# A change to a kernel

A Trainium2 kernel in raw Bass. Each change is traced through the code before it is run; then its result is given, and at the end why.

## The inputs

From the reference program:

~~~python
D_MODEL = 1024
BATCH = 1
SEQ = 256
DEPTH = 2
GRID_W = 64
CTX_LEN = 256
HEAD_DIM = 64
BLOCK = 128
WINDOW = 128
ROPE_BASE = 10000.0
NORM_EPS = 1e-6
NEG_INF = -1e30
N_BRANCH = 4
BRANCH_WIDTH = 256
RW_HEADS = 4
RW_WIDTH = RW_HEADS * HEAD_DIM
RW_DECAY_LORA = 64
RW_AAA_LORA = 64
RW_MV_LORA = 32
RW_GATE_LORA = 128
RW_GN_EPS = 64e-5
SW_HEADS = 4
SW_KV_HEADS = 2
MLA_HEADS = 4
MLA_NOPE = 64
MLA_ROPE = 32
MLA_V = 64
MLA_Q_RANK = 256
MLA_KV_RANK = 128
GA_HEADS = 4
GA_KV_HEADS = 2
D_FF = 3584
N_EXPERTS = 8
TOP_K = 2
D_FF_EXPERT = 3584
MOE_BLOCK = 128
IN_WIDTHS = (4 * RW_WIDTH,
             SW_HEADS * HEAD_DIM, SW_KV_HEADS * HEAD_DIM, SW_KV_HEADS * HEAD_DIM,
             MLA_Q_RANK, MLA_KV_RANK, MLA_ROPE,
             GA_HEADS * HEAD_DIM, GA_KV_HEADS * HEAD_DIM, GA_KV_HEADS * HEAD_DIM,
             N_BRANCH * D_MODEL)
kernel_name = 'hybrid_flow_backbone'
~~~

The reference program's inputs, by name, type and shape:

~~~text
x: float32 [1, 256, 1024]
c: float32 [1, 1024]
ctx: float32 [1, 256, 1024]
c_ctx: float32 [1024]
w_mod: float32 [2, 1024, 6144]
b_mod: float32 [2, 6144]
norm1: float32 [2, 1024]
norm2: float32 [2, 1024]
w_in: float32 [2, 1024, 6560]
w_branch: float32 [2, 4, 256, 1024]
w_out: float32 [2, 1024, 1024]
rw_mu: float32 [2, 2, 1024]
rw_w0: float32 [2, 2, 256]
rw_w1: float32 [2, 2, 256, 64]
rw_w2: float32 [2, 2, 64, 256]
rw_a0: float32 [2, 2, 256]
rw_a1: float32 [2, 2, 256, 64]
rw_a2: float32 [2, 2, 64, 256]
rw_v0: float32 [1, 256]
rw_v1: float32 [1, 256, 32]
rw_v2: float32 [1, 32, 256]
rw_g1: float32 [2, 256, 128]
rw_g2: float32 [2, 128, 256]
rw_k_k: float32 [2, 256]
rw_k_a: float32 [2, 256]
rw_r_k: float32 [2, 256]
rw_ln_w: float32 [2, 256]
rw_ln_b: float32 [2, 256]
sw_sink: float32 [2, 4]
mla_q_norm: float32 [2, 256]
mla_w_uq: float32 [2, 256, 384]
mla_kv_norm: float32 [2, 128]
mla_w_ukv: float32 [2, 128, 512]
ga_q_norm: float32 [2, 64]
ga_k_norm: float32 [2, 64]
ffn_w1: float32 [1, 1024, 3584]
ffn_w3: float32 [1, 1024, 3584]
ffn_w2: float32 [1, 3584, 1024]
moe_router: float32 [1, 1024, 8]
moe_w1: float32 [1, 8, 1024, 3584]
moe_w3: float32 [1, 8, 1024, 3584]
moe_w2: float32 [1, 8, 3584, 1024]
final_norm: float32 [1024]
~~~

## The kernel

This version passes the check below. Parts that the changes do not touch are left out, as marked.

~~~python
import numpy as np
import concourse.bass as bass
from concourse import mybir
from contextlib import ExitStack
P = 128
D = 1024
KD = D // P
CTX = 256
LAT = 256
TOK = CTX + LAT
DEPTH = 2
UW = 2048
UC = UW // KD
RING = 4
# ... lines 15 to 27 left out
MOD_UNITS = 6 * D // UC
# ... lines 29 to 34 left out
for _name, _w in (("c", 8), ("cc", 8), ("b_mod", 96), ("norm1", 16), ("norm2", 16), ("final", 8), ("mu", 32),
                  ("w0", 8), ("a0", 8), ("v0", 2), ("k_k", 4), ("k_a", 4), ("r_k", 4), ("ln_w", 4), ("ln_b", 4),
                  ("mla_q", 4), ("mla_kv", 2), ("ga_q", 2), ("ga_k", 2), ("sink", 8), ("eps", 1), ("eps_kk", 1),
# ... lines 38 to 47 left out
NSM = _n
CN = {}
# ... lines 50 to 54 left out
    CN[_name] = _n
    _n += _w
NCN = _n
FIRST_CN = CN["ident"]
PROJ_UNITS, MERGE_UNITS, OUT_UNITS = 10, 20, 4
# ... lines 60 to 66 stand in the diff
NORM_MOD_TILES = ((0, 4, 16), (30, 34))
# ... lines 68 to 77 stand in the diff
                    for at, mods, rest in zip(ATTENTION_IN, ATTENTION_MODS,
                                              (MERGE_UNITS + OUT_UNITS + FFN_IN_UNITS + FFN_OUT_UNITS,
                                               MERGE_UNITS + OUT_UNITS)))
assert LAYER_UNITS[1][-1] == DENSE_UNITS - 1
HALVES = [(u, b) for units in LAYER_UNITS for u in units for b in range(2)]
LAYER_END = (2 * len(LAYER_UNITS[0]), len(HALVES))
LAYER_START = (0, LAYER_END[0])
ATT_AT, GATE_AT = 8, 2 * PROJ_UNITS
OUT_AT = GATE_AT + 2 * MERGE_UNITS
# ... lines 87 to 93 stand in the diff
KK_, G_, KS_, TMP_ = 0, 2, 4, 6
TH_, AH_, GH_, VH_ = 16, 17, 18, 19
LW_, Q_, A_, KDIR_ = 20, 22, 24, 26
HATS_ = 28
Y_, VT_ = 18, 14
# ... lines 99 to 105 left out
ROWS = 43
LOGIT_ROWS = ROWS
MT, SG, MTMP = 20, 30, 38
NSQ, NR = {"n1": 16, "n2": 30, "final": 30}, {"n1": 24, "n2": 38, "final": 38}
IN_ORDER = (6, 7, 2, 3, 4, 5, 0, 1)
# ... lines 111 to 116 left out
        rows, cols = key
        return self.ap[rows, cols.start - CTX:cols.stop - CTX]
class Book:
    def __init__(self, known):
        self.known, self.marks, self.count, self.known_next = known, {}, {}, {}
    def tick(self, sem, *step):
        self.count[sem.name] = self.count.get(sem.name, 0) + 1
        self.marks[step] = (sem.name, self.count[sem.name])
        return sem, 1
    def same(self, step, other):
        self.marks[other] = self.marks[step]
    def again(self, sem):
        self.count[sem.name] = 0
    def reached(self, sem):
        return self.count.get(sem.name, 0)
def backbone(nc, wstream, small, vecs, consts, router, xin, out, known):
# ... lines 133 to 135 left out
    with ctx:
        def sb(name, shape, dt=F32):
            return ctx.enter_context(nc.sbuf_tensor(name, shape, dt))
        def sem(name):
            return ctx.enter_context(nc.semaphore(name))
        ring = sb("ring", [P, RING, UW])
        high_at = nc.sbuf_base
        ring_at = high_at - 4 * RING * UW
        sb("weights_high_room", [P, 4, HALF])
        xT = sb("xT", [P, KD, TOK])
        hT_at = nc.sbuf_base
        hT = sb("hT", [P, KD, TOK])
# ... lines 148 to 150 left out
        sm = sb("sm", [P, NSM])
        vec = sb("vec", [P, NVEC])
        cn = sb("cn", [P, NCN])
        csil = sb("csil", [P, KD, 32])
        modT = sb("modT", [P, DEPTH, 48, 2])
# ... lines 156 to 166 left out
        nm = sb("nm", [P, 4])
        dn = sb("dn", [P, 4])
        es = sb("es", [P, 4])
        rs = sb("rs", [P, 4])
        bank = [ctx.enter_context(nc.psum_tensor(f"bank{i}", [P, TOK], F32)) for i in range(8)]
        unit_loaded = [sem(f"unit_loaded{i}") for i in range(RING)]
        moe_loaded = [sem(f"moe_loaded{i}") for i in range(MOE_RING)]
        unit_used = sem("unit_used")
# ... lines 175 to 180 stand in the diff
        pooled = sem("pooled")
        tick = book.tick
        by_name = {s.name: s for s in (unit_used, products, vectors, scalars, pooled)}
        def done(*step):
            name, value = book.known.get(step, ("products", 1))
            return by_name[name], value
        def T(i, n=1):
            return arena[:, i, :] if n == 1 else arena[:, i:i + n, :]
        def V(name, i=0, n=1):
            return vec[:, VEC[name] + i:VEC[name] + i + n]
        def C(name, n=128, at=0):
            return cn[:, CN[name] + at:CN[name] + at + n]
        def S(name, at=0, n=128):
            return sm[:, SM[name] + at:SM[name] + at + n]
# ... lines 195 to 256 left out
        router_w = sb("router_w", [P, KD, 32])
# ... lines 258 to 272 left out
        wh = part("weights_high", [P, 4, HALF], high_at)
        ring_low = part("weights_low", [P, RING, UW], ring_at)
        more = T(25, 12).rearrange("p a b -> p (a b)").rearrange("p (s w) -> p s w", s=MOE_RING - RING)
        more_low = part("more_weights_low", [P, MOE_RING - RING, UW], tile_at(25))
        def split_tiles(name, i, n=KD):
            return part(name, [P, n, TOK], tile_at(i))
        h_low = part("h_low", [P, KD, TOK], hT_at)
        h_parts = {"rwkv": (split_tiles("h_high_rwkv", 28), split_tiles("h_low_rwkv", 36)),
                   "attention": (split_tiles("h_high_attention", 28), split_tiles("h_low_attention", 36)),
                   "gates": (split_tiles("h_high_gates", 8), h_low),
                   "ffn": (split_tiles("h_high_ffn", 30), h_low)}
        y_high = (split_tiles("y_high0", 16, 4), split_tiles("y_high1", 40, 4))
        y_low = split_tiles("y_low", 0)
        m_high, m_low = split_tiles("m_high", 8), split_tiles("m_low", MT)
# ... lines 287 to 292 stand in the diff
            s = q % MOE_RING
            return (ring[:, s, :], ring_low[:, s, :]) if s < RING else (more[:, s - RING, :], more_low[:, s - RING, :])
        more_high = part("more_weights_high", [P, UW], tile_at(37))
        def moe_high(q):
            a = q % AHEAD
# ... lines 298 to 307 left out
        ys = part("y_rows_high", [P, D], tile_at(21))
        yl = part("y_rows_low", [P, D], tile_at(41))
# ... lines 310 to 312 left out
        e_products, e_scalars, e_vectors = sem("e_products"), sem("e_scalars"), sem("e_vectors")
        moe_used = sem("moe_used")
# ... lines 315 to 317 left out
        def in_pass(i, *step):
            name, value = book.known.get(step, ("e_products", 1))
            s = by_name[name]
            return s, (i + 1) * per_pass(s) + value
        block = ctx.enter_context(nc.Block())
# ... lines 323 to 331 stand in the diff
            norm_mods_at = {LAYER_UNITS[0][OUT_AT // 2] + RING: (0, done("branch product", 0, 31)),
                            LAYER_UNITS[0][DOWN_AT // 2] + RING: (1, done("w3", 0, FT - 1))}
            for u in range(RING, DENSE_UNITS):
                if u in norm_mods_at:
                    part_, room_free = norm_mods_at[u]
                    sp.wait_ge(*room_free)
                    for i, t in enumerate(NORM_MOD_TILES[part_]):
                        sp.dma_start(norm_mod_room(t), wstream[NORM_MOD_AT + part_ * len(NORM_MODS[0]) + i])\
                            .then_inc(norm_mods_loaded, 16)
                sp.wait_ge(unit_used, u - RING + 1)
# ... lines 342 to 347 stand in the diff
                else:
                    sp.wait_ge(*done("root", ("n2", 1)))
                sp.dma_start(moe_slot(s)[0], wstream[DENSE_UNITS + s]).then_inc(moe_loaded[s], 16)
            with sp.Fori(1, EXPERTS * MOE_UNITS // MOE_RING) as i:
                for s in range(MOE_RING):
                    sp.wait_ge(moe_used, MOE_RING * i + (MOE_UNITS + s - MOE_RING + 1))
                    sp.dma_start(moe_slot(s)[0], wstream[MOE_RING * i + (DENSE_UNITS + s)]).then_inc(moe_loaded[s], 16)
            sp.wait_ge(*done("over"))
            again = sp.value_load(over_i[0:1, 0:1], min_val=0, max_val=3)
            def load(first, j, q):
                s = q % MOE_RING
                sp.wait_ge(moe_used, j * MOE_UNITS + ((EXPERTS + 1) * MOE_UNITS + q - MOE_RING + 1))
                sp.dma_start(moe_slot(s)[0], wstream[first + q]).then_inc(moe_loaded[s], 16)
            def first_unit(j):
                e = sp.value_load(over_i[0:1, bass.ds(j + 1, 1)], min_val=0, max_val=EXPERTS - 1)
                return sp.snap(e * MOE_UNITS + DENSE_UNITS)
# ... lines 364 to 366 left out
            with sp.If(again > 0):
                with sp.Fori(0, again) as j:
# ... lines 369 to 374 left out
            for k in (0, KD // 2):
                sp.wait_ge(*done("final", k + KD // 2 - 1))
                sp.dma_start(out[:, k:k + KD // 2, :], hT[:, k:k + KD // 2, CTX:TOK]).then_inc(out_stored, 16)
            sp.wait_ge(out_stored, 32)
        @block.tensor
        def _(pe):
# ... lines 381 to 387 left out
            def next_half():
# ... lines 389 to 392 left out
                return j, wh[:, j % 4, :], ring_low[:, u % RING, cols]
# ... lines 394 to 397 left out
            def project(o, w, stage, l, cols, width=P):
                high, low = h_parts[stage]
                for k in range(KD):
                    pe.wait_ge(*done("h low", stage, l, k))
# ... lines 402 to 404 left out
            def mod_row(l, m, b):
                u = MOD_AT[l, m]
                pe.wait_ge(unit_loaded[u % RING], 16 * (u // RING + 1))
                mod_row_of(ring[:, u % RING, :], b).then_inc(*tick(unit_used, "mod row product", l, m))
            def norm_mod_row(part_, i):
                (l, m), b = NORM_MODS[part_][i], norm_mods(part_)[1][i]
                pe.wait_ge(norm_mods_loaded, 16 * (len(NORM_MODS[0]) * (1 + part_) - part_))
                mod_row_of(norm_mod_room(NORM_MOD_TILES[part_][i]), b).then_inc(*tick(products, "mod row product", l, m))
            def norm_mod_turns(part_):
                for i, (l, m) in norm_mods(part_)[0]:
                    mod_turn(l, m, i, norm_mods(part_)[1][i])
            def mod_row_of(w, b):
                for k in range(KD):
                    for c in range(2):
                        g = 2 * (k % 2) + c
                        at = k * UC + c * P
                        ins = mm(bank[b][32 * g:32 * g + 32, 0:P], csil[:, k, :], w[:, at:at + P], k < 2, k >= KD - 2)
                return ins
            def mod_turn(l, m, half, b):
# ... lines 424 to 442 stand in the diff
                    ins = mm(bank[b][:, cols], C("ones"), T(NSQ[tag[0]] + k)[:, cols], k == 0, k == KD - 1)
                if KD - 1 in some:
                    ins.then_inc(*tick(products, "mean square", tag))
            def mean_square_of_sum(tag, cols, b):
                pe.wait_ge(*done("square added", tag, KD - 2))
                mm(bank[b][:, cols], C("ones"), T(NSQ[tag[0]])[:, cols], True, False)
# ... lines 449 to 455 stand in the diff
                    pe.wait_ge(*done("h low", stage, l, k))
                    at = slice(k * P, (k + 1) * P)
                    for b, (j, *w) in enumerate(halves):
# ... lines 459 to 470 stand in the diff
                        half_done(project(bank[i % 4][:], w, "rwkv", l, slice(0, TOK)), j, "f product", l, t)
                    if i == 2:
                        inner(l)
                    if i == 3:
                        direction(l, 0)
# ... lines 476 to 482 left out
            def inner(l):
                pe.wait_ge(small_loaded, 16 * (l + 1))
                pe.wait_ge(const_loaded, 32)
                for k in range(2):
                    pe.wait_ge(*done("shift", l, 6 + k))
                for n, name in enumerate(("w1", "a1", "g1") + (("v1",) if l else ())):
# ... lines 489 to 502 left out
            def second_decays(l):
                half_rows = slice(HD, 2 * HD)
                for j in range(2):
                    pe.wait_ge(*done("f0", l, IN_ORDER[4 + j]))
# ... lines 507 to 514 left out
            def kk_sums(l):
                for j in range(2):
                    pe.wait_ge(*done("decay", l, 0, j))
                    pe.wait_ge(*done("kk square", l, j))
# ... lines 519 to 675 left out
            def solve(l, n):
# ... lines 677 to 684 left out
                pe.wait_ge(*done("masked D", l, n))
# ... lines 686 to 690 left out
                else:
                    second_rates(l)
                    for i in (6, 7):
                        pe.wait_ge(*done("f0", l, IN_ORDER[i]))
# ... lines 695 to 761 left out
            def attention_in(l):
# ... lines 763 to 772 left out
                def head_var(j):
                    pe.wait_ge(*done("y square", l, j))
# ... lines 775 to 781 left out
                def norm_sum(n):
                    name, tiles, width = norm_jobs[n]
                    cols = slice(key_only(l, name), TOK)
                    pe.wait_ge(*(done("y root", l, n) if n < 2 else done("k taken", l, n - 2)))
                    for i in range(len(tiles)):
                        pe.wait_ge(*done("prep square", l, n, i))
# ... lines 788 to 790 left out
                def q_up(h):
                    pe.wait_ge(*(done("branch a", l, h) if h < 2 else done("prep root", l, h - 2)))
# ... lines 793 to 807 left out
                def rotate(n):
# ... lines 809 to 817 left out
                    else:
                        pe.wait_ge(*(done("prep root", l, n + 1) if n else done("k taken", l, 3)))
# ... lines 820 to 823 left out
                both = []
# ... lines 825 to 880 left out
            def attention(l):
# ... lines 882 to 937 left out
                for n in range(steps_of(l)):
                    if n < len(pairs):
                        scores(n)
                    for i, m in enumerate(mods_at(l, n)):
                        if m:
                            pe.wait_ge(*done("mod", *mods[m - 1]))
# ... lines 944 to 959 left out
            def merge(l):
                cols = slice(lo(l), TOK)
                last = len(pairs_of(l)) - 1
                for cp in range(4):
# ... lines 964 to 967 left out
                    both = [next_half() for _ in range(2)]
# ... lines 969 to 1009 left out
            def dense_ffn(l):
                pe.wait_ge(*done("mod", *NORM_MODS[0][-1]))
# ... lines 1012 to 1049 left out
            pe.wait_ge(const_loaded, 16)
# ... lines 1051 to 1066 left out
            pe.wait_ge(router_loaded, 16)
# ... lines 1068 to 1197 left out
        def _(act):
            act.dma_start(cn[:, 0:FIRST_CN], consts[:, 0:FIRST_CN]).then_inc(const_loaded, 16)
            def f(o, i, func, **kw):
                return nc.scalar.activation(o, i, func, **kw)
            def own():
                act.wait_ge(scalars, book.reached(scalars))
            def root(o, i, scale, eps, *step):
                f(o, i, ACT.Sqrt, scale=scale, bias=eps).then_inc(*tick(scalars, *step))
            def square(tag, k, cols):
                f(T(NSQ[tag[0]] + k)[:, cols], xT[:, k, cols], ACT.Square).then_inc(*tick(scalars, "square", tag, k))
            def rms_root(tag, cols, b):
                act.wait_ge(*done("mean square", tag))
                root(T(NR[tag[0]])[:, cols], bank[b][:, cols], 1.0 / D, V("eps"), "root", tag)
# ... lines 1211 to 1222 left out
            def h_high(stage, l, k, cols):
                high, _ = h_parts[stage]
                f(high[:, k, cols], hT[:, k, cols], ACT.Copy).then_inc(*tick(scalars, "h high", stage, l, k))
            def modulate(l, which, cols_of, stage=None, some=range(KD)):
                for k in some:
                    act.wait_ge(*done("x scaled", (f"n{which}", l), k))
                    act.wait_ge(*done("gains", l, which - 1, k // 2))
                    act.wait_ge(*done("mod", l, EARLY_MODS // 2 + k // 2 if which == 1 else MOD_UNITS - 1))
                    for n, (cols, s) in enumerate(cols_of):
                        ins = f(hT[:, k, cols], hT[:, k, cols], ACT.Identity, scale=gain[:, l, which - 1, k, s:s + 1],
                                bias=modT[:, l, (which - 1) * 24 + k, s:s + 1])
                    ins.then_inc(*tick(scalars, "h", l, which, k))
                    if stage and k > some[0] + 1:
                        act.wait_ge(*done("h", l, which, k - 1))
                        h_high(stage, l, k - 1, slice(0, TOK))
                    if stage and k == some[0]:
                        act.wait_ge(*done("h", l, which, k))
                        h_high(stage, l, k, slice(0, TOK))
                if stage:
                    act.wait_ge(*done("h", l, which, some[-1]))
                    h_high(stage, l, some[-1], slice(0, TOK))
            split = [0]
            def weights_high(upto):
                while split[0] < upto:
                    j = split[0]
                    split[0] += 1
                    u, cols = half_at(j)
                    act.wait_ge(unit_loaded[u % RING], 16 * (u // RING + 1))
                    if j >= 4:
                        act.wait_ge(*done("used", j - 4))
                    f(wh[:, j % 4, :], ring[:, u % RING, cols], ACT.Copy).then_inc(*tick(scalars, "weights high", j))
            act.wait_ge(vec_loaded, 16)
            f(csil[:, :, 0:2], V("c", 0, 16).rearrange("p (s k) -> p k s", s=2), ACT.Silu).then_inc(*tick(scalars, "silu c"))
            def mod_row(l, m, half, b):
                act.wait_ge(*done("mod row product", l, m))
                f(T(ROWS)[:, half * P:(half + 1) * P], bank[b][:, 0:P], ACT.Copy).then_inc(*tick(scalars, "mod row", l, m))
            def mod_bias(l, m, b):
                act.wait_ge(*done("mod product", l, m))
                for c in range(2):
                    ins = f(modT[:, l, 2 * m + c, :], bank[b][:, UC + 2 * c:UC + 2 * c + 2], ACT.Identity,
                            bias=V("b_mod", 48 * l + 2 * m + c))
                ins.then_inc(*tick(scalars, "mod", l, m))
            def take_norm_mods(part_):
                for i, (l, m) in norm_mods(part_)[0]:
                    mod_row(l, m, i, norm_mods(part_)[1][i])
# ... lines 1268 to 1292 stand in the diff
            for l in range(DEPTH):
                at, end = LAYER_START[l], LAYER_END[l]
                if l == 1:
                    squares(("n1", l), slice(0, TOK), (0, 2), 0, at, KD - 1)
                    take_norm_mods(1)
                    modulate(l, 1, both, "rwkv")
                weights_high(at + 4)
                act.wait_ge(*done("shift weights", l))
                def inner():
                    for n, (name, func, dst) in enumerate((("w1", ACT.Tanh, TH_), ("a1", ACT.Copy, AH_),
# ... lines 1303 to 1306 left out
                def decays(d):
                    for j in range(2):
                        act.wait_ge(*done("decay product", l, d, j))
                        f(X(d, LW_, j), bank[j if d else 4 + j][:], ACT.Sigmoid, bias=V("w0", l * 4 + d * 2 + j))\
                            .then_inc(*tick(scalars, "decay", l, d, j))
                def rates(d):
                    for j in range(2):
                        act.wait_ge(*done("rate product", l, d, j))
                        f(X(d, A_, j), bank[6 + j][:], ACT.Sigmoid, bias=V("a0", l * 4 + d * 2 + j))\
# ... lines 1316 to 1339 left out
                def gates_up():
# ... lines 1341 to 1343 left out
                    if l:
                        for j, tile in enumerate((GH_, VH_)):
                            act.wait_ge(*done("v product", l, j))
                            f(T(tile), bank[4 + j][:], ACT.Sigmoid, bias=V("v0", j)).then_inc(*tick(scalars, "v gate", l, j))
                for i, t in enumerate(IN_ORDER):
                    act.wait_ge(*done("f product", l, t))
                    if i in RAW_BEFORE:
                        act.wait_ge(*done("shift", l, IN_ORDER[RAW_BEFORE[i]]))
# ... lines 1352 to 1442 left out
                for j in range(2):
                    act.wait_ge(*done("y centred", l, j))
                    f(T(TMP_ + j)[:, cols], T(Y_ + j)[:, cols], ACT.Square).then_inc(*tick(scalars, "y square", l, j))
# ... lines 1446 to 1449 left out
                for j in range(2):
                    act.wait_ge(*done("y scaled", l, j))
                    f(T(Y_ + j)[:, cols], T(Y_ + j)[:, cols], ACT.Identity, scale=V("ln_w", 2 * l + j),
                      bias=V("ln_b", 2 * l + j)).then_inc(*tick(scalars, "y affine", l, j))
# ... lines 1454 to 1461 left out
                def norm_squares(n):
# ... lines 1463 to 1465 left out
                    for i, t in enumerate(tiles):
                        f(T(SQ[n] + i)[:, ncols], T(t)[:, ncols], ACT.Square).then_inc(*tick(scalars, "prep square", l, n, i))
# ... lines 1468 to 1533 left out
                def row_of(m):
                    if m >= 2:
                        act.wait_ge(*done("mod product", *mods[m - 2]))
# ... lines 1537 to 1574 left out
                if l == 0:
                    act.dma_start(sm[:], small[1]).then_inc(small_loaded, 16)
# ... lines 1577 to 1610 left out
            def expert_pass(i):
# ... lines 1612 to 1627 left out
                for p in range(PAIRS):
# ... lines 1629 to 1631 left out
                    f(gact[:, p % 2, :], bank[3 + p % 2][:, 0:UC], ACT.Silu).then_inc(*tick(e_scalars, "silu", p))
# ... lines 1633 to 1673 left out
        def _(dve):
# ... lines 1675 to 1677 left out
            def step(ins, *name):
                ins.then_inc(*tick(vectors, *name))
            fresh = [0]
            def chain(ins):
                fresh[0] += 1
                ins.then_inc(*tick(vectors, "chain", fresh[0]))
                own()
            def gains(l, which, pair=None):
                first, count = (0, KD) if pair is None else (2 * pair, 2)
                dve.wait_ge(*done("mod", l, (MOD_UNITS - 1 if which else EARLY_MODS - 1) if pair is None else
                                  EARLY_MODS // 2 + pair))
                sc = modT[:, l, 24 * which + 8 + first:24 * which + 8 + first + count, :]
                g = V(("norm1", "norm2")[which], KD * l + first, count).unsqueeze(2).to_broadcast([P, count, 2])
                step(vx.scalar_tensor_tensor(gain[:, l, which, first:first + count], sc, 1.0, g, ALU.add, ALU.mult),
                     "gains", l, which, first // 2)
# ... lines 1693 to 1713 stand in the diff
            split = [0]
            def weights_low(upto):
                while split[0] < upto:
                    j = split[0]
                    split[0] += 1
                    u, cols = half_at(j)
                    dve.wait_ge(*done("weights high", j))
                    step(vx.tensor_tensor(ring_low[:, u % RING, cols], ring[:, u % RING, cols],
                                          wh[:, j % 4, :].bitcast(F32), ALU.subtract), "weights low", j)
            def h_low(stage, l, k, cols):
                high, low = h_parts[stage]
                dve.wait_ge(*done("h high", stage, l, k))
                step(vx.tensor_tensor(low[:, k, cols], hT[:, k, cols], high[:, k, cols].bitcast(F32), ALU.subtract),
                     "h low", stage, l, k)
            def h_lows(stage, l, cols):
                for k in range(KD):
                    h_low(stage, l, k, cols)
            def shift_weights(l):
                chain(vx.tensor_tensor(mu0[:], V("mu", 16 * l, 8), V("mu", 16 * l + 8, 8), ALU.add))
                chain(vx.tensor_scalar(mu0[:], mu0[:], -1.0, 1.0, ALU.mult, ALU.add))
                step(vx.tensor_scalar(omka[:], V("k_a", 2 * l, 2), -1.0, 1.0, ALU.mult, ALU.add), "shift weights", l)
            def features(l):
                at = LAYER_START[l]
                weights_low(at + 4)
                for i, t in enumerate(IN_ORDER):
# ... lines 1739 to 1741 left out
                    chain(vx.scalar_tensor_tensor(o[:, :, 1:], raw[:, :, :-1], V("mu", 16 * l + t), o[:, :, 1:],
                                                  ALU.mult, ALU.add))
                    step(vx.scalar_tensor_tensor(o[:, :, :-1], raw[:, :, 1:], V("mu", 16 * l + 8 + t), o[:, :, :-1],
                                                 ALU.mult, ALU.add), "shift", l, t)
# ... lines 1746 to 1753 left out
                    if i == 4:
                        dve.wait_ge(*done("kk root", l))
# ... lines 1756 to 1759 left out
                    if i == 5:
# ... lines 1761 to 1771 left out
                        dve.wait_ge(*done("f product", l, IN_ORDER[6]))
# ... lines 1773 to 1886 left out
            def mask_blocks(l, n):
# ... lines 1888 to 1891 left out
                for p in range(2):
# ... lines 1893 to 1896 left out
                    vx.tensor_tensor(EC[:, 0, own_heads], x[:, 0], mask("far" + low, HD, 2), ALU.mult)                        .then_inc(*tick(vectors, "masked D", l, n))
                dve.wait_ge(*done("masked D", l, n))
                step(vx.tensor_tensor(FG_of[n % 2][:, 0], DD[:, 1], mask("eye64"), ALU.add), "F1", l, n)
            def add(l, n, kind, b, at, name):
# ... lines 1901 to 1961 left out
            def head_norm(l):
# ... lines 1963 to 1972 left out
                for j in range(2):
                    dve.wait_ge(*done("y root", l, j))
# ... lines 1975 to 1985 left out
            def attention_prep(l):
                at, lat = LAYER_START[l] + ATT_AT, slice(CTX, TOK)
                def norm(n):
                    name, tiles, width = norm_jobs[n]
                    cols = slice(key_only(l, name), TOK)
                    dve.wait_ge(*done("prep root", l, n))
# ... lines 1992 to 2022 left out
            def attention(l):
                pairs = pairs_of(l)
                scale = [HD ** -0.5, 96 ** -0.5, HD ** -0.5]
                def both(n):
# ... lines 2027 to 2073 left out
            def add_square(tag, k, cols):
                dve.wait_ge(*done("square", tag, k))
                own()
                total = T(NSQ[tag[0]])[:, cols]
                step(vx.tensor_tensor(total, total, T(NSQ[tag[0]] + k)[:, cols], ALU.add), "square added", tag, k)
            def merge(l):
# ... lines 2080 to 2090 left out
                for n in range(32):
                    cp, i, c = n // 8, n % 8 // 2, n % 2
                    if n % 8 == 0:
                        weights_low(at + GATE_AT + 10 * cp + 12)
# ... lines 2095 to 2100 left out
                    else:
                        chain(vx.tensor_tensor(T(MTMP)[:, cols], T(SG + n % 8)[:, cols], bank[4 + n % 4][:, cols],
                                               ALU.mult))
                        step(vx.tensor_tensor(m, m, T(MTMP)[:, cols], ALU.add), "merged", l, n)
# ... lines 2105 to 2109 left out
                weights_low(at + OUT_AT + 4)
                for t in range(KD):
# ... lines 2112 to 2117 left out
                    if t >= 2:
                        add_square(("n2", l), t - 1, cols)
                    weights_low(min(at + OUT_AT + t + 5, at + OUT_AT + KD))
                    if l == 0 and t >= KD // 2:
                        weights_low(at + FFN_AT + t - KD // 2 + 1)
            step(vx.memset(csil[:, :, 2:32], 0.0), "csil rest")
            dve.wait_ge(vec_loaded, 16)
            for l in range(DEPTH):
# ... lines 2126 to 2132 stand in the diff
                attention_prep(l)
                attention(l)
                gains(l, 1)
                merge(l)
                scale_x(("n2", l), slice(lo(l), TOK), l, None if l else "ffn")
                if l == 0:
                    at = LAYER_START[l]
                    weights_low(at + FFN_AT + 4)
# ... lines 2141 to 2144 left out
                    for t in range(FT):
                        if t % 2 == 0:
                            weights_low(at + FFN_AT + 2 * t + 6)
# ... lines 2148 to 2150 left out
                        weights_low(at + FFN_AT + (2 * t + 7 if t % 2 == 0 else 2 * t + 6))
                        if t >= FT - 4:
                            hidden_low(t - FT + 4)
                    for k in range(FT):
                        weights_low(at + DOWN_AT + k + 1)
                        if k >= 4:
                            hidden_low(k)
                    for t in range(KD):
                        dve.wait_ge(*done("down product", l, t))
                        residual(l, 2, t, bank[t])
                        if t >= 2:
                            add_square(("n1", 1), t - 1, slice(0, TOK))
                    weights_low(LAYER_START[1] + 2)
# ... lines 2164 to 2240 left out
                def low(q):
                    dve.wait_ge(*in_pass(i, "high", q))
                    rest(q).then_inc(*tick(e_vectors, "low", q))
# ... lines 2244 to 2315 left out
            dve.wait_ge(*done("root", ("final",)))
# ... lines 2317 to 2321 left out
def layouts(x, ctx, c, c_ctx, w_mod, b_mod, norm1, norm2, w_in, w_branch, w_out, rw_mu, rw_w0, rw_w1, rw_w2,
# ... lines 2323 to 2333 left out
    def side_by_side(tiles):
        nonlocal n
        stream[n].reshape(P, KD, UC)[:] = tiles.transpose(1, 0, 2)
        n += 1
    def by_columns(m, c0=0, c1=None):
        t = m.reshape(-1, P, m.shape[1])
        for a in range(c0, m.shape[1] if c1 is None else c1, UC):
            put(t[:, :, a:a + UC])
    def swap_heads(cols):
        return np.concatenate([np.arange(HD) + cols + HD * h for h in (0, 2, 1, 3)])
    def projections(l):
        w = w_in[l]
        t = w.reshape(KD, P, -1)
        for i in IN_ORDER[::2]:
            put(t[:, :, i * P:i * P + UC])
# ... lines 2349 to 2354 left out
    def merge(l):
        gates = w_in[l].reshape(KD, P, -1)[:, :, 2464:]
        wb = w_branch[l].reshape(KD, P, D)
        for cp in range(4):
            for i in range(4):
                put(gates[:, :, i * D + cp * UC:i * D + (cp + 1) * UC])
            put(wb[:, :, cp * UC:(cp + 1) * UC])
        by_columns(w_out[l])
    def by_rows(m):
        nonlocal n
        for a in range(0, m.shape[0], 2 * P):
            stream[n].reshape(P, 2, D)[:] = m[a:a + 2 * P].reshape(2, P, D).transpose(1, 0, 2)
# ... lines 2367 to 2373 stand in the diff
        modulation(*lm)
    merge(0)
    for a in range(0, FF, UC):
        put(ffn_w1[0].reshape(KD, P, FF)[:, :, a:a + UC])
        put(ffn_w3[0].reshape(KD, P, FF)[:, :, a:a + UC])
    by_rows(ffn_w2[0])
    projections(1)
    for lm in ATTENTION_MODS[1]:
        modulation(*lm)
    merge(1)
    assert n == DENSE_UNITS
    e = stream[n:NORM_MOD_AT].reshape(EXPERTS, MOE_UNITS, P, UW)
    for i in range(EXPERTS):
        wide = e[i, :2 * PAIRS].reshape(PAIRS, 2, P, KD // 2, 2, UC)
        for n, m in enumerate((moe_w1, moe_w3)):
            wide[:, :, :, :, n] = m[0, i].reshape(2, KD // 2, P, PAIRS, UC).transpose(3, 0, 2, 1, 4)
        e[i, 2 * PAIRS:].reshape(PAIRS, P, 2, D)[:] = moe_w2[0, i].reshape(PAIRS, 2, P, D).transpose(0, 2, 1, 3)
# ... lines 2391 to 2396 stand in the diff
        def fill(name, m):
            small[l, :m.shape[0], SM[name]:SM[name] + m.shape[1]] = m
        def two(m):
            return m.reshape(2, P, -1).transpose(1, 0, 2).reshape(P, -1)
        fill("w1", two(np.concatenate([rw_w1[l, 0], rw_w1[l, 1]], 1)))
# ... lines 2402 to 2416 left out
    for name, v in (("c", c), ("cc", c_ctx), ("b_mod", b_mod), ("norm1", norm1), ("norm2", norm2),
# ... lines 2418 to 2423 left out
    vecs[:, VEC["eps"]], vecs[:, VEC["eps_kk"]], vecs[:, VEC["eps_gn"]] = 1e-6, 1e-12, 64e-5
    tokens = np.concatenate([ctx[0], x[0]], 0)
    xin = np.ascontiguousarray(tokens.reshape(TOK, KD, P).transpose(2, 1, 0))
    router = np.zeros((P, KD, 32), np.float32)
    router[:, :, :EXPERTS] = moe_router[0].reshape(KD, P, EXPERTS).transpose(1, 0, 2)
    return stream, small, vecs, router, xin
def constants():
    cn = np.zeros((P, NCN), np.float32)
    def put(name, m):
        cn[:m.shape[0], CN[name]:CN[name] + m.shape[1]] = m
    row, col = np.arange(P)[:, None], np.arange(P)[None, :]
# ... lines 2435 to 2478 left out
def kernel(**inputs):
    import concourse.bacc as bacc
    from concourse.bass_utils import run_bass_kernel_spmd as run
    stream, small, vecs, router, xin = layouts(**{k: np.asarray(v) for k, v in inputs.items()})
    arrays = {"wstream": stream, "small": small, "vecs": vecs, "consts": constants(), "router": router, "xin": xin}
    steps = {}
    for _ in range(2):
        nc = bacc.Bacc("TRN2", target_bir_lowering=False, num_devices=1)
        aps = [nc.dram_tensor(k, a.shape, mybir.dt.from_np(a.dtype), kind="ExternalInput").ap()
               for k, a in arrays.items()]
        out = nc.dram_tensor("out", (P, KD, LAT), F32, kind="ExternalOutput").ap()
        steps = backbone(nc, *aps, out, steps)
# ... lines 2491 to 2493 left out
~~~

## The check

Each version is built for the chip and then run in the instruction-level simulator with its race detector on. The run must end, and the outputs must be finite and agree with the reference within bounds. A version can fail by a data race, a semaphore race, a deadlock, NaN or inf, wrong values, a read of memory that it has not written, or a refusal by the build. The simulator fills memory that was never written with NaN and refuses most reads of bytes that still belong to an earlier tile. The race detector takes semaphore waits and drains, with what follows from them, as order. Queue order serves between TensorE's matmuls and transposes, except in the row-tile case below; on another engine it does not order a compute instruction's write after an earlier compute instruction's read, whatever the distance. It also counts as data races, when nothing orders them, two engines on one PSUM bank and 32-partition quadrant, reads included; two matmuls from different row tiles of one tiling mode into one bank and quadrant; and two Pool instructions in which different Q7 cores both read or both write the same 16 partitions, the cores being counted from each operand's start partition. A wait on an engine's compute instruction covers its earlier compute instructions. Most reads of SBUF or PSUM bytes last written under another tensor's name are refused, padding included.

## Change 1, to the kernel above

~~~diff
--- before.py
+++ after.py
@@ -60,7 +60,8 @@
 MIXER_UNITS = PROJ_UNITS + MERGE_UNITS + OUT_UNITS
 FFN_IN_UNITS, FFN_OUT_UNITS = 2 * PAIRS, FT // 2
 NORM_MOD_COUNT = 5
-DENSE_UNITS = 2 * MOD_UNITS - NORM_MOD_COUNT + 2 * MIXER_UNITS + FFN_IN_UNITS + FFN_OUT_UNITS
+EARLY_RING = 4
+DENSE_UNITS = EARLY_RING + 2 * (MOD_UNITS - 2 * D // UC) + 2 * D // UC - NORM_MOD_COUNT + 2 * MIXER_UNITS + FFN_IN_UNITS + FFN_OUT_UNITS
 EARLY_MODS = 2 * D // UC
 EARLY_ORDER = [m for pair in range(EARLY_MODS // 2) for m in (pair, EARLY_MODS // 2 + pair)]
 NORM_MODS = ([(1, EARLY_MODS + n) for n in range(3)], [(1, EARLY_MODS + 3 + n) for n in range(2)])
@@ -68,10 +69,10 @@
 assert NORM_MOD_COUNT == sum(len(mods) for mods in NORM_MODS)
 ATTENTION_MODS = ([(0, m) for m in range(EARLY_MODS, MOD_UNITS)] + [(1, m) for m in range(EARLY_MODS)],
                   [(1, m) for m in range(EARLY_MODS + NORM_MOD_COUNT, MOD_UNITS)])
-ATTENTION_IN = [EARLY_MODS + PROJ_UNITS]
+ATTENTION_IN = [EARLY_RING + PROJ_UNITS]
 ATTENTION_IN.append(ATTENTION_IN[0] + len(ATTENTION_MODS[0]) + MERGE_UNITS + OUT_UNITS + FFN_IN_UNITS + FFN_OUT_UNITS
                     + PROJ_UNITS)
-MOD_AT = {(0, m): n for n, m in enumerate(EARLY_ORDER)}
+MOD_AT = {(0, m): n for n, m in enumerate(EARLY_ORDER[:EARLY_RING])}
 for _at, _mods in zip(ATTENTION_IN, ATTENTION_MODS):
     MOD_AT.update({lm: _at + n for n, lm in enumerate(_mods)})
 LAYER_UNITS = tuple([at - PROJ_UNITS + u for u in range(PROJ_UNITS)] + [at + len(mods) + u for u in range(rest)]
@@ -87,7 +88,8 @@
 FFN_AT = 2 * MIXER_UNITS
 DOWN_AT = FFN_AT + 2 * FFN_IN_UNITS
 NORM_MOD_AT = DENSE_UNITS + EXPERTS * MOE_UNITS
-ALL_UNITS = NORM_MOD_AT + NORM_MOD_COUNT
+EARLY_AT = NORM_MOD_AT + NORM_MOD_COUNT
+ALL_UNITS = EARLY_AT + EARLY_MODS - EARLY_RING
 assert MOE_UNITS % MOE_RING == 0 and MOE_UNITS % AHEAD == 0
 NT = 44
 R_, K_, V_, Z_ = 8, 10, 12, 14
@@ -175,6 +177,7 @@
         x_loaded, vec_loaded, const_loaded = sem("x_loaded"), sem("vec_loaded"), sem("const_loaded")
         small_loaded, router_loaded, out_stored = sem("small_loaded"), sem("router_loaded"), sem("out_stored")
         norm_mods_loaded = sem("norm_mods_loaded")
+        early_mods_loaded = sem("early_mods_loaded")
         products = sem("products")
         vectors = sem("vectors")
         scalars = sem("scalars")
@@ -287,6 +290,10 @@
         hid_high, hid_low = split_tiles("hid_high", 38, 4), split_tiles("hid_low", 0, FT)
         def norm_mod_room(t):
             return T(t, 4).rearrange("p a b -> p (a b)")
+        def early_room(i):
+            return norm_mod_room(4 * i)
+        def early_banks(n):
+            return 4 + n % 2, 6 + n % 2
         def norm_mods(part_):
             return list(enumerate(NORM_MODS[part_])), ((5, 6, 7), (1, 2))[part_]
         def moe_slot(q):
@@ -323,9 +330,9 @@
         @block.sync
         def _(sp):
             sp.dma_start(vec[:], vecs).then_inc(vec_loaded, 16)
+            for k in (0, KD // 2):
+                sp.dma_start(xT[:, k:k + KD // 2, :], xin[:, k:k + KD // 2, :]).then_inc(x_loaded, 16)
             for u in range(RING):
-                if u == 1:
-                    sp.dma_start(xT[:], xin).then_inc(x_loaded, 16)
                 sp.dma_start(ring[:, u, :], wstream[u]).then_inc(unit_loaded[u], 16)
             scratch = {units[0] + u: l for l, units in enumerate(LAYER_UNITS) for u in (5, 6, 7)}
             assert all(u % RING for u in scratch)
@@ -342,6 +349,13 @@
                 if u in scratch:
                     sp.wait_ge(*done("hats", scratch[u], 1, 1))
                 sp.dma_start(ring[:, u % RING, :], wstream[u]).then_inc(unit_loaded[u % RING], 16)
+                if u == RING:
+                    for i in range(EARLY_MODS - EARLY_RING):
+                        sp.dma_start(early_room(i), wstream[EARLY_AT + i]).then_inc(early_mods_loaded, 16)
+                if u == RING + 1:
+                    sp.dma_start(cn[:, FIRST_CN:NCN], consts[:, FIRST_CN:NCN]).then_inc(const_loaded, 16)
+                    sp.dma_start(sm[:], small[0]).then_inc(small_loaded, 16)
+                    sp.dma_start(router_w[:], router).then_inc(router_loaded, 16)
             for s in range(MOE_RING):
                 if s < RING:
                     sp.wait_ge(unit_used, DENSE_UNITS - (DENSE_UNITS - 1 - s) % RING)
@@ -424,19 +438,39 @@
                 pe.wait_ge(*done("mod row", l, m))
                 mm(bank[b][:, UC:UC + 4], T(ROWS)[:, half * P:(half + 1) * P], C("sel", 4))\
                     .then_inc(*tick(products, "mod product", l, m))
+            def early_row(n):
+                m, b = EARLY_ORDER[n], early_banks(n)[0]
+                if n < EARLY_RING:
+                    mod_row(0, m, b)
+                else:
+                    pe.wait_ge(early_mods_loaded, 16 * (n - EARLY_RING + 1))
+                    mod_row_of(early_room(n - EARLY_RING), b).then_inc(*tick(products, "mod row product", 0, m))
+            def early_turn(n):
+                if n >= 2:
+                    pe.wait_ge(*done("mod", 0, EARLY_ORDER[n - 2]))
+                mod_turn(0, EARLY_ORDER[n], n % 2, early_banks(n)[1])
             def first_modulation():
                 pe.wait_ge(*done("csil rest"))
-                for n in range(EARLY_MODS + 1):
-                    if n < EARLY_MODS:
-                        if n >= 2:
-                            pe.wait_ge(*done("mod row", 0, EARLY_ORDER[n - 2]))
-                        mod_row(0, EARLY_ORDER[n], n % 2)
-                    if n >= 1:
-                        if n >= 3:
-                            pe.wait_ge(*done("mod", 0, EARLY_ORDER[n - 3]))
-                        mod_turn(0, EARLY_ORDER[n - 1], (n - 1) % 2, 3 - n % 2)
+                for n in range(EARLY_RING):
+                    early_row(n)
                     if n == 0:
-                        mean_square(("n1", 0), slice(0, TOK), 4)
+                        mean_square_of_sum(("n1", 0), slice(0, TOK), 2)
+                    early_turn(n)
+                early_row(EARLY_RING)
+                project_two(bank[0:2], "rwkv", 0, *(("f product", 0, t) for t in IN_ORDER[0:2]), between=early_steps)
+            def early_steps(k):
+                if k == 0:
+                    early_turn(4)
+                    early_row(5)
+                if k == 1:
+                    early_turn(5)
+                if k == 2:
+                    early_row(6)
+                if k == 3:
+                    early_turn(6)
+                if k == 4:
+                    early_row(7)
+                    early_turn(7)
             def mean_square(tag, cols, b=0, some=range(KD)):
                 for k in some:
                     pe.wait_ge(*done("square", tag, k))
@@ -449,7 +483,7 @@
                 pe.wait_ge(*done("square", tag, KD - 1))
                 mm(bank[b][:, cols], C("ones"), T(NSQ[tag[0]] + KD - 1)[:, cols], False, True)\
                     .then_inc(*tick(products, "mean square", tag))
-            def project_two(o, stage, l, *steps):
+            def project_two(o, stage, l, *steps, between=None):
                 halves = [next_half() for _ in range(2)]
                 high, low = h_parts[stage]
                 for k in range(KD):
@@ -459,12 +493,14 @@
                         ins = three(o[b][:], (w[0][:, at], w[1][:, at]), (high[:, k, :], low[:, k, :]), k == 0, k == KD - 1)
                         if k == KD - 1:
                             half_done(ins, j, *steps[b])
+                    if between:
+                        between(k)
             def rwkv_in(l):
                 if l:
                     pe.wait_ge(*done("mod", *NORM_MODS[1][-1]))
                     project_two(bank[0:2], "rwkv", l, *(("f product", l, t) for t in IN_ORDER[0:2]))
                 for i, t in enumerate(IN_ORDER):
-                    if i >= 2 * l:
+                    if i >= 2:
                         j, *w = next_half()
                         if i >= 4:
                             pe.wait_ge(*done("f0", l, IN_ORDER[i - 4]))
@@ -1268,25 +1304,14 @@
                 for i, (l, m) in norm_mods(part_)[0]:
                     mod_bias(l, m, norm_mods(part_)[1][i])
             both = [(slice(0, CTX), 1), (slice(CTX, TOK), 0)]
-            for n in range(EARLY_MODS + 1):
-                if n < EARLY_MODS:
-                    if n >= 2:
-                        act.wait_ge(*done("mod product", 0, EARLY_ORDER[n - 2]))
-                    mod_row(0, EARLY_ORDER[n], n % 2, n % 2)
-                if n >= 1:
-                    mod_bias(0, EARLY_ORDER[n - 1], 3 - n % 2)
-                if n == 0:
-                    act.wait_ge(x_loaded, 16)
-                    for k in range(KD):
-                        square(("n1", 0), k, slice(0, TOK))
-                    rms_root(("n1", 0), slice(0, TOK), 4)
-                if n == EARLY_MODS:
-                    weights_high(1)
-                if n >= 4 and n % 2 == 0:
-                    modulate(0, 1, both, "rwkv", range(0 if n == 4 else n - 2, n))
-            act.dma_start(cn[:, FIRST_CN:NCN], consts[:, FIRST_CN:NCN]).then_inc(const_loaded, 16)
-            act.dma_start(sm[:], small[0]).then_inc(small_loaded, 16)
-            act.dma_start(router_w[:], router).then_inc(router_loaded, 16)
+            f(nm[:, 3:4], V("eps"), ACT.Sqrt)
+            act.wait_ge(x_loaded, 32)
+            for k in range(KD):
+                square(("n1", 0), k, slice(0, TOK))
+            rms_root(("n1", 0), slice(0, TOK), 2)
+            modulate(0, 1, both, "rwkv", range(2))
+            weights_high(2)
+            modulate(0, 1, both, "rwkv", range(2, KD))
             def first_high(q):
                 act.wait_ge(moe_loaded[q], 16)
                 f(moe_high(q), moe_slot(q)[0], ACT.Copy).then_inc(*tick(scalars, "first high", q))
@@ -1693,21 +1718,71 @@
                 if pair is None:
                     for other in range(1, KD // 2):
                         book.same(("gains", l, which, 0), ("gains", l, which, other))
+            def early_row(n):
+                m = EARLY_ORDER[n]
+                dve.wait_ge(*done("mod row product", 0, m))
+                if n >= 2:
+                    dve.wait_ge(*done("mod product", 0, EARLY_ORDER[n - 2]))
+                step(vx.tensor_copy(T(ROWS)[:, n % 2 * P:(n % 2 + 1) * P], bank[early_banks(n)[0]][:, 0:P]), "mod row", 0, m)
+            def early_mod(n):
+                m = EARLY_ORDER[n]
+                dve.wait_ge(*done("mod product", 0, m))
+                step(vx.tensor_tensor(modT[:, 0, 2 * m:2 * m + 2, :],
+                                      bank[early_banks(n)[1]][:, UC:UC + 4].rearrange("p (c s) -> p c s", c=2),
+                                      V("b_mod", 2 * m, 2).unsqueeze(2).to_broadcast([P, 2, 2]), ALU.add), "mod", 0, m)
+            def first_scale():
+                tag, cols = ("n1", 0), slice(0, TOK)
+                def scaled(k):
+                    step(vx.tensor_tensor(hT[:, k, cols], xT[:, k, cols], T(NR["n1"])[:, cols], ALU.mult), "x scaled", tag, k)
+                def low(k):
+                    h_low("rwkv", 0, k, cols)
+                for k in range(1, KD - 1):
+                    add_square(tag, k, cols)
+                for n in range(2):
+                    early_row(n)
+                    early_mod(n)
+                dve.wait_ge(*done("root", tag))
+                chain(vx.reciprocal(T(NR["n1"])[:, cols], T(NR["n1"])[:, cols]))
+                gains(0, 0, 0)
+                scaled(0)
+                scaled(1)
+                early_row(2)
+                scaled(2)
+                early_mod(2)
+                early_row(3)
+                scaled(3)
+                early_mod(3)
+                gains(0, 0, 1)
+                low(0)
+                weights_low(1)
+                early_row(4)
+                weights_low(2)
+                scaled(4)
+                low(1)
+                early_mod(4)
+                early_row(5)
+                scaled(5)
+                low(2)
+                early_mod(5)
+                gains(0, 0, 2)
+                scaled(6)
+                early_row(6)
+                scaled(7)
+                low(3)
+                low(4)
+                early_mod(6)
+                early_row(7)
+                early_mod(7)
+                gains(0, 0, 3)
+                for k in range(5, KD):
+                    low(k)
             def scale_x(tag, cols, l=None, stage=None):
                 if tag == ("n2", 1):
                     vx.memset(acc[:, 6:8, :], 0.0)
                 dve.wait_ge(*done("root", tag))
                 chain(vx.reciprocal(T(NR[tag[0]])[:, cols], T(NR[tag[0]])[:, cols]))
-                early = tag == ("n1", 0)
-                if early:
-                    gains(0, 0, 0)
-                    gains(0, 0, 1)
                 for k in range(KD + 4 if stage else KD):
                     if k >= 4 and stage:
-                        if early and k in (8, 10):
-                            gains(0, 0, k // 2 - 2)
-                            if k == 10:
-                                weights_low(1)
                         h_low(stage, l, k - 4, slice(0, TOK))
                     if k < KD:
                         step(vx.tensor_tensor(hT[:, k, cols], xT[:, k, cols], T(NR[tag[0]])[:, cols], ALU.mult), "x scaled", tag, k)
@@ -2126,7 +2201,10 @@
                 if l:
                     gains(l, 0)
                 shift_weights(l)
-                scale_x(("n1", l), slice(0, TOK), l, "rwkv")
+                if l == 0:
+                    first_scale()
+                else:
+                    scale_x(("n1", l), slice(0, TOK), l, "rwkv")
                 features(l)
                 scans(l)
                 head_norm(l)
@@ -2367,7 +2445,7 @@
             n += 1
     def modulation(l, m):
         side_by_side(w_mod[l].reshape(KD, P, 6 * D)[:, :, m * UC:(m + 1) * UC])
-    for m in EARLY_ORDER:
+    for m in EARLY_ORDER[:EARLY_RING]:
         modulation(0, m)
     projections(0)
     for lm in ATTENTION_MODS[0]:
@@ -2391,6 +2469,8 @@
     n = NORM_MOD_AT
     for lm in NORM_MODS[0] + NORM_MODS[1]:
         modulation(*lm)
+    for m in EARLY_ORDER[EARLY_RING:]:
+        modulation(0, m)
     assert n == ALL_UNITS
     small = np.zeros((DEPTH, P, NSM), np.float32)
     for l in range(DEPTH):
~~~

### Trace

1. The diff, in order.
 - Constants: `EARLY_RING = 4`. `DENSE_UNITS`, `ATTENTION_IN` and `MOD_AT` now count four early units. `EARLY_AT` and `ALL_UNITS` put four units at the end of `wstream`.
 - New semaphore `early_mods_loaded`.
 - `early_room(i)` is arena tiles 4i..4i+3. `early_banks(n)` is 4+n%2 and 6+n%2.
 - SP: `xT` in two halves on `x_loaded`. Four room loads after unit 4. The `cn`, `sm` and `router_w` loads after unit 5.
 - PE: new `early_row`, `early_turn` and `first_modulation`. `early_steps` runs inside `project_two` (banks 0, 1). The mean square goes to bank 2.
 - ACT: early copies and biases removed, a warming Sqrt into `nm[:, 3:4]`, `weights_high(2)`.
 - DVE: `early_row`, `early_mod` and `first_scale`. `scale_x` loses its early branch.
 - Layout: the stream order follows.

2. Counts. `MOD_UNITS` = 24 and `EARLY_MODS` = 8, so `EARLY_ORDER` = 0,4,1,5,2,6,3,7. The modulation part of `DENSE_UNITS` was 48-5 = 43. It is now 4+2*16+8-5 = 39, so four fewer. `ATTENTION_IN[0]` = 14 and the layer starts at unit 4. All later units move by four, which keeps each u % 4, so `assert all(u % RING for u in scratch)` keeps its result. The layout writes modulations 0,4,1,5 first, then 2,6,3,7 after the five norm units, ending at `ALL_UNITS`. This agrees with `wstream[EARLY_AT + i]`.

3. Ring use. PE rows n = 0..3 call `mod_row(0, m, b)` and tick `unit_used` to 1..4. Rows 4..7 tick `products` instead. SP at u = 4 waits for `unit_used` 1 and refills slot 0; u = 5 waits for 2. `weights_high(2)` takes both halves of unit 4 behind `unit_loaded[0]` at 32. The counts agree.

4. Room bytes. A tile is 512 fp32, so four tiles are the 2048 of one unit. The rooms are tiles 0-15. Squares use 16-23, the root 24, high parts 28-35, low parts 36-43. `ROWS` is 43, the same tile as low part k = 7. `low(7)` comes after `early_mod(7)`, which waits for `mod product` 7, PE's last read of the rows. That question closes. Rooms are written and read under the arena's name.

5. Can PE and DVE meet on one bank? Row n writes bank 4+n%2. DVE copies it, and `mod_turn` waits for `mod row` n before PE writes 6+n%2. Row 2 returns to bank 4 after turn 1, so after copy 0. Turn n waits for `mod` n-2, the last reader of its bank. `project_two` holds banks 0 and 1, and the root reads bank 2. No pair is unordered. In `T(ROWS)`, DVE row n waits for `mod product` n-2 before overwriting the half.

6. Does the interleave lock up?
 - DVE adds squares 1..6, which ACT produces without waiting for DVE. PE's mean square waits for addition 6 and square 7, then issues turn 0. DVE takes rows and mods 0 and 1, then the root.
 - DVE `early_row(4)` needs PE row 4, issued before `project_two`. `weights_low(2)` follows, while PE's k = 0 needs it and `low(0)`. This advances.
 - PE between(0) gives turn 4 and row 5, between(1) turn 5, between(2) row 6, between(3) turn 6, between(4) row 7 and turn 7.
 - DVE places `low(1)` before `early_mod(4)`, `low(2)` before `early_mod(5)`, and `low(3)`, `low(4)` before `early_mod(6)`.
 - ACT gives high part 3 after modulating k = 4, which needs gains pair 2; that pair follows `early_mod(5)`, mod 6. High part 4 follows k = 5, and high part 5 follows k = 6, which needs pair 3, issued before `low(5)`. No cycle is seen.

7. The moved loads. PE has `pe.wait_ge(const_loaded, 16)` with the second `cn` load now on SP. SP issues it after `unit_used` 2, thus after PE's row 1. The wait stands ahead of left-out lines 1051 to 1066, where `first_modulation` would be called, and its mean square and turn need `cn` in any case. The second increment then cannot meet the 16 wait. `small_loaded` starts with one load and is waited at 16. For `x_loaded`, ACT waits for 32, the total of both halves, so it does not matter which half completes first.

8. The room loads. SP issues, with no wait inside the loop:
 `for i in range(EARLY_MODS - EARLY_RING): sp.dma_start(early_room(i), wstream[EARLY_AT + i]).then_inc(early_mods_loaded, 16)`
 The total is 64. PE reads after `pe.wait_ge(early_mods_loaded, 16 * (n - EARLY_RING + 1))`: n = 4 at 16, n = 5 at 32, n = 6 at 48, n = 7 at 64.
 Question: what ties the first 16 to room 0? SP's only wait before the loop is `unit_used` 1; its next wait comes after all four are issued. PE orders nothing between the loads either, since its first wait on this semaphore is for n = 4. All four can therefore be in flight together.

9. Does being on one queue help? The Trainium skill's DMA page says completion is not FIFO per issuing engine. It says that two DMAs in flight on one semaphore can let an intermediate wait pass before the earlier data has landed; one semaphore per in-flight slot is its rule. So 16 may come partly from rooms 1..3, and PE would read tiles 0-3 too early. The 32 and 48 waits have the same defect; only 64 is sound. The neighbouring norm loads wait for full batches instead: `16 * (len(NORM_MODS[0]) * (1 + part_) - part_)` is 48 for three loads, then 80 for five, and the second batch waits for `w3`. Nothing comparable guards the new loads.

10. Remaining places. The warming Sqrt writes `nm[:, 3:4]` after `vec_loaded`; a wait on later ACT work covers it. DVE's `early_mod` reads one PSUM tensor, with `b_mod` from SBUF, in fp32, which is legal. `gains(0, 0, pair)` waits for `mod` 4+pair, which is EARLY_ORDER[1], [3], [5], [7], each issued earlier by DVE. In `rwkv_in`, i < 2 is skipped because `project_two` has done it for both layers.

11. Weighing. Banks, tiles, counts and the interleave close. The open fault is the intermediate waits on `early_mods_loaded`: increments from four unordered loads can meet the waits at 16, 32 and 48. It does not depend on the schedule, since all four loads are issued without a wait between them. The read of `early_room(0)` is also unordered with its load, but the semaphore wait is met first. The forecast is a semaphore race at the wait for 16.

Verdict before the run: it fails with a semaphore race (chance of passing: 9 in 100).

### Result

The version failed with a semaphore race.

~~~text
SemaphoreRace: PE (I-1095) waits for semaphore $119 early_mods_loaded >= 16, which can be met by SP (I-87) (incremented it to 16) and also by SP (I-90) (incremented it to 64): on hardware the wait may pass after either.
~~~

## Trying a fix

Steps 8, 9 and 11 found this fault. The message's wait for 16 is row 4's; I-87 adds the first 16, I-90 the last, to 64, in the simulator's order. The waits at 32 and 48 share the slip. Each room needs its own semaphore.

~~~diff
--- before.py
+++ after.py
@@ -178,5 +178,5 @@
         small_loaded, router_loaded, out_stored = sem("small_loaded"), sem("router_loaded"), sem("out_stored")
         norm_mods_loaded = sem("norm_mods_loaded")
-        early_mods_loaded = sem("early_mods_loaded")
+        early_mods_loaded = [sem(f"early_mods_loaded{i}") for i in range(EARLY_MODS - EARLY_RING)]
         products = sem("products")
         vectors = sem("vectors")
@@ -352,5 +352,5 @@
                 if u == RING:
                     for i in range(EARLY_MODS - EARLY_RING):
-                        sp.dma_start(early_room(i), wstream[EARLY_AT + i]).then_inc(early_mods_loaded, 16)
+                        sp.dma_start(early_room(i), wstream[EARLY_AT + i]).then_inc(early_mods_loaded[i], 16)
                 if u == RING + 1:
                     sp.dma_start(cn[:, FIRST_CN:NCN], consts[:, FIRST_CN:NCN]).then_inc(const_loaded, 16)
@@ -444,5 +444,5 @@
                     mod_row(0, m, b)
                 else:
-                    pe.wait_ge(early_mods_loaded, 16 * (n - EARLY_RING + 1))
+                    pe.wait_ge(early_mods_loaded[n - EARLY_RING], 16)
                     mod_row_of(early_room(n - EARLY_RING), b).then_inc(*tick(products, "mod row product", 0, m))
             def early_turn(n):
~~~

Each of the four semaphores receives one 16 and is waited for at 16, so rows 4 to 7 each depend on exactly their own room. The loads stay in flight together. Three more semaphores should fit below 256, the failing one being $119. The remaining risk is a second fault that the first hid, such as another wait on const_loaded in left-out lines, or a meeting on tiles 0 to 15. The printed order of banks, rows and the interleave closes. Chance of passing: 82 in 100.

The patched version passed the check.

The pass confirms that a semaphore per room closes the waits for rows 4 to 7; the patched version was not run on a chip. The patch cures the fault and gives up nothing: the four room loads still go out with no wait between them, and the rest of the change stands. No other printed place shows the slip. The doubt about `const_loaded` in left-out lines was open before the run, and the pass settles it only for the simulator.

## Why change 1 failed

The deciding rule is on the Trainium skill's DMA page: completion is not FIFO per issuing engine, and with two DMAs in flight on one semaphore an intermediate wait may pass before the earlier data has landed. Before the change these units came through the ring, with one `unit_loaded` semaphore per slot and a `unit_used` wait before each refill. The page reports stale reads from this on trn2.

On a chip. `mod_row_of(early_room(0), b)` could take unfinished weights (not run).

The trace in hindsight. The forecast of the trace was right. Steps 8 and 9 decided it: they set the four unwaited loads against the intermediate waits and applied the skill's completion rule. Recounted, these hold: 39 modulation units in `DENSE_UNITS` against 43, `ATTENTION_IN[0]` = 14, norm waits of 48 and 80. Step 7 leaned on left-out code for where `first_modulation` is called, and step 10 for the later wait that covers `nm[:, 3:4]`. The patched version keeps the rooms, banks, interleave and moved loads unchanged, so its pass settles those doubts for the simulator only.

To carry over. When a change puts several DMAs in flight on one semaphore, check whether any wait asks for less than the full total. If a consumer needs the loads one at a time, each in-flight load needs its own semaphore.
